# A change to a kernel

A Trainium2 kernel in Tile. Each change is traced through the code before it is run; then its result is given, and at the end why.

## The inputs

From the reference program:

~~~python
D_MODEL = 2048
BATCH = 1
SEQ = 128
DEPTH = 2
DEC_BATCH = 1
DEC_SEQ = 256
PAST_LEN = 128
GRID_W = 64
N_FNO_LAYERS = (DEPTH + 1) // 2
N_SSD_LAYERS = DEPTH // 2
FNO_WIDTH = 2 * D_MODEL
FNO_GROUPS = 16
FNO_GROUP_DIM = FNO_WIDTH // FNO_GROUPS
SSD_WIDTH = 2 * D_MODEL
SSD_HEAD_DIM = 64
SSD_HEADS = SSD_WIDTH // SSD_HEAD_DIM
SSD_GROUPS = 8
SSD_D_STATE = 128
SSD_CONV_W = 5
SSD_CONV_DIM = SSD_WIDTH + 2 * SSD_GROUPS * SSD_D_STATE
SSD_IN_DIM = SSD_WIDTH + SSD_CONV_DIM + 2 * SSD_HEADS
CHUNK = 128
DEEPNORM_ALPHA = (2 * DEPTH) ** 0.25
DEEPNORM_BETA = (8 * DEPTH) ** -0.25
LN_EPS = 1e-5
kernel_name = "fnet_ssd_hybrid_diffusion_step"
_drawn_inputs = setup_inputs
def setup_inputs(seed: int = 0) -> dict:
    key = jax.random.key(seed)
    ks = jax.random.split(key, 24)
    f32 = jnp.float32
    nrm = lambda k, s, sc: jax.random.normal(k, s, f32) * sc
    dt0 = jnp.exp(jax.random.uniform(ks[14], (N_SSD_LAYERS, 2, SSD_HEADS), f32,
                                     math.log(1e-3), math.log(1e-1)))
    return {
        "x_prompt": nrm(ks[0], (BATCH, SEQ, D_MODEL), 1.0),
        "x_sample": nrm(ks[1], (DEC_BATCH, DEC_SEQ, D_MODEL), 1.0),
        "state_ssd_ctx": nrm(ks[2], (DEC_BATCH, N_SSD_LAYERS, 2, SSD_HEADS, SSD_HEAD_DIM, SSD_D_STATE), 0.1),
        "c": nrm(ks[3], (DEC_BATCH, D_MODEL), 1.0),
        "c_ctx": nrm(ks[4], (D_MODEL,), 1.0),
        "w_ada": nrm(ks[5], (DEPTH, D_MODEL, 3 * D_MODEL), 0.5 * D_MODEL ** -0.5),
        "b_ada": nrm(ks[6], (DEPTH, 3 * D_MODEL), 0.02),
        "ln_g": 1.0 + nrm(ks[7], (DEPTH, D_MODEL), 0.02),
        "ln_b": nrm(ks[8], (DEPTH, D_MODEL), 0.02),
        "fno_w_in": nrm(ks[9], (N_FNO_LAYERS, D_MODEL, 2 * FNO_WIDTH), D_MODEL ** -0.5),
        "fno_w_out": nrm(ks[10], (N_FNO_LAYERS, FNO_WIDTH, D_MODEL), DEEPNORM_BETA * FNO_WIDTH ** -0.5),
        "ssd_w_in": nrm(ks[11], (N_SSD_LAYERS, D_MODEL, SSD_IN_DIM), D_MODEL ** -0.5),
        "ssd_conv_w": nrm(ks[12], (N_SSD_LAYERS, SSD_CONV_W, SSD_CONV_DIM), SSD_CONV_W ** -0.5),
        "ssd_conv_b": nrm(ks[13], (N_SSD_LAYERS, SSD_CONV_DIM), 0.02),
        "ssd_dt_bias": dt0 + jnp.log(-jnp.expm1(-dt0)),
        "ssd_a_log": jnp.log(jax.random.uniform(ks[15], (N_SSD_LAYERS, 2, SSD_HEADS), f32, 1.0, 16.0)),
        "ssd_d": 1.0 + nrm(ks[16], (N_SSD_LAYERS, SSD_HEADS), 0.1),
        "ssd_norm_w": 1.0 + nrm(ks[17], (N_SSD_LAYERS, SSD_WIDTH), 0.02),
        "ssd_w_out": nrm(ks[18], (N_SSD_LAYERS, SSD_WIDTH, D_MODEL), DEEPNORM_BETA * SSD_WIDTH ** -0.5),
    }
def setup_inputs(seed=0):
    import zlib
    import numpy as np
    out = dict(_drawn_inputs(seed))
    spreads = {}
    factors = {'state_ssd_ctx': 4.463, 'ssd_d': 8.0, 'ssd_norm_w': 8.0}
    for name, (base, spread) in spreads.items():
        noise = np.random.default_rng([zlib.crc32(name.encode()), seed]).standard_normal(out[name].shape)
        drawn = base * np.exp(spread * noise) if base else spread * noise
        out[name] = __import__('jax').numpy.asarray(drawn.astype(out[name].dtype))
    for name, factor in factors.items():
        out[name] = (out[name] * factor).astype(out[name].dtype)
    return out
~~~

## The kernel

This version passes the check below. Parts that the changes do not touch are left out, as marked.

~~~python
# ... lines 1 to 4 stand in the diff
from concourse import mybir
F32 = mybir.dt.float32
F32R = mybir.dt.float32r
AF = mybir.ActivationFunctionType
ALU = mybir.AluOpType
PSUM = bass.MemoryType.PSUM
DRAM = bass.MemoryType.DRAM
D = 2048
# ... lines 13 to 19 stand in the diff
NEG = -float(2.0 ** 100)
LTINY = 60.0 * math.log(2.0)
class Builder:
    def __init__(self, tc, a):
        self.tc, self.nc, self.a = tc, tc.nc, a
# ... lines 25 to 31 stand in the diff
        self.n += 1
        return f"{s}_{self.n}"
    def bank(self):
        return self.pps.tile([128, 512], F32, tag="ps", name=self.nm("ps"))
    def slot(self, pool, tag, dt=F32, shape=(128, T)):
        return pool.tile(list(shape), dt, tag=tag, name=self.nm(tag))
    def split(self, src, pool, tagh, tagl, n):
        nc = self.nc
        hi = pool.tile([128, n], F32R, tag=tagh, name=self.nm(tagh))
        lo = pool.tile([128, n], F32R, tag=tagl, name=self.nm(tagl))
        self.split_to(src, hi, lo)
        return hi, lo
    def split_to(self, src, hi, lo):
        self.nc.scalar.copy(hi, src)
        self.nc.vector.tensor_tensor(lo, src, hi.bitcast(F32), op=ALU.subtract)
    def unit(self, src):
        if self.pre:
# ... lines 49 to 59 stand in the diff
            next(self.adaq, None)
        return out
    def pop(self):
        if self.pend:
# ... lines 64 to 72 stand in the diff
        n = len(terms)
        for i, (lh, ll, rh, rl) in enumerate(terms):
            nc.tensor.matmul(out, lh, rh, start=start and i == 0, stop=False)
            nc.tensor.matmul(out, lh, rl, start=False, stop=False)
            nc.tensor.matmul(out, ll, rh, start=False, stop=stop and i == n - 1)
    def const(self, name, pool, shape, rounded=False):
        t = pool.tile(list(shape), F32, tag="c_" + name, name="c_" + name)
        self.nc.sync.dma_start(t, self.a[name])
        return t
    def run(self):
        tc = self.tc
        with tc.tile_pool(name="cst", bufs=1) as self.pc, tc.tile_pool(
            name="raw", bufs=4
        ) as self.praw, tc.tile_pool(name="hl", bufs=3) as self.phl, tc.tile_pool(
            name="hp", bufs=32
        ) as self.ph, tc.tile_pool(
            name="pps", bufs=8, space=PSUM
        ) as self.pps, tc.tile_pool(
            name="drm", bufs=1, space=DRAM
        ) as self.pd:
            self.setup()
            self.layer0()
            self.layer1()
    def setup(self):
        nc, pc, pd = self.nc, self.pc, self.pd
        self.ident = self.const("ident", pc, (128, 128))
# ... lines 99 to 103 left out
        self.cT = pc.tile([128, KT, 2], F32, tag="cT", name="cT")
        nc.sync.dma_start(self.cT, self.a["cT"])
        nc.scalar.activation(self.cT, self.cT, AF.Silu)
        self.mod = [pc.tile([128, KT, 4], F32, tag=f"mod{i}", name=f"mod{i}") for i in range(2)]
        self.xres = [pd.tile([128, D], F32, tag=f"xres{i}", name=f"xres{i}") for i in range(3)]
# ... lines 109 to 111 left out
    def newton_start(self, pool, var, n, tg="", eng=None):
        eng = eng or self.nc.vector
        v, y, q = (pool.tile([128, n], F32, tag=x + tg, name=self.nm(x)) for x in ("rv", "ry", "rq"))
        eng.tensor_scalar(v, var, EPS, None, op0=ALU.add)
        self.nc.scalar.activation(q, v, AF.Sqrt)
        return v, y, q, eng
    def newton_end(self, vyq):
# ... lines 119 to 122 left out
        eng.tensor_scalar(q, q, -0.5, 1.5, op0=ALU.mult, op1=ALU.add)
        eng.tensor_tensor(y, y, q, op=ALU.mult)
        return y
    def newton_rstd(self, pool, var, n, tg="", eng=None):
        return self.newton_end(self.newton_start(pool, var, n, tg, eng))
    def norm(self, pool, x, out):
# ... lines 129 to 137 left out
        for i in range(2):
            c = slice(1024 * i, 1024 * i + 1024)
            nc.scalar.activation(out[:, c], x[:, c], AF.Identity, bias=nb[:, 0:1], scale=rstd[:, 0:1])
    def to_hT(self, pool, xs, kts, mod, hT):
        nc = self.nc
        for kt in kts:
            ps = self.bank()
            for t in range(3):
                nc.tensor.transpose(ps[:, 128 * t : 128 * t + 128], xs[t][:, 128 * kt : 128 * kt + 128], self.ident)
            hm = pool.tile([128, T], F32, tag="hm", name=self.nm("hm"), bufs=3)
            nc.vector.tensor_scalar(hm[:, 0:128], ps[:, 0:128], mod[:, kt, 2:3], mod[:, kt, 0:1], op0=ALU.mult, op1=ALU.add)
            nc.scalar.activation(hm[:, 128:T], ps[:, 128:T], AF.Identity, bias=mod[:, kt, 1:2], scale=mod[:, kt, 3:4])
            hT[kt] = self.split(hm, self.ph, "h", "h", T)
    def arr1_unit(self, bank, t, lhs, unit, kt0, first, last):
        nc = self.nc
        wh, wl = unit
        c = slice(128 * t, 128 * t + 128)
        for i in range(2):
            rh, rl = wh[:, 512 * i : 512 * i + 512], wl[:, 512 * i : 512 * i + 512]
            lh, ll = lhs(kt0 + i)
            nc.tensor.matmul(bank, lh[:, c], rh, start=first and i == 0, stop=False)
            nc.tensor.matmul(bank, lh[:, c], rl, start=False, stop=False)
            nc.tensor.matmul(bank, ll[:, c], rh, start=False, stop=last and i == 1)
    def arr1_chunk(self, banks, lhs, src, nk, tail=0):
        held = []
        ts = sorted(banks) if isinstance(banks, dict) else range(3)
        for kp in range(nk):
            u = self.unit(src[kp])
            lhs(2 * kp), lhs(2 * kp + 1)
            if kp >= nk - tail:
                held.append((kp, u))
                continue
            for t in ts:
                self.arr1_unit(banks[t], t, lhs, u, 2 * kp, kp == 0, kp == nk - 1)
        for t in ts:
            for kp, u in held:
                self.arr1_unit(banks[t], t, lhs, u, 2 * kp, kp == 0, kp == nk - 1)
    def arr2_tile(self, src, hT):
        nc = self.nc
        ps = self.bank()
        o = ps[:, 0:T]
        for half in range(2):
            wh, wl = self.unit(src[half])
            if half == 1:
                self.pop()
            for i in range(8):
                kt = 8 * half + i
                c = slice(128 * i, 128 * i + 128)
                hh, hl = hT[kt]
                nc.tensor.matmul(o, wh[:, c], hh, start=kt == 0, stop=False)
                nc.tensor.matmul(o, wh[:, c], hl, start=False, stop=False)
                nc.tensor.matmul(o, wl[:, c], hh, start=False, stop=kt == KT - 1)
        return o
    def layer0(self):
# ... lines 192 to 251 stand in the diff
                ps2[:, 0:8].rearrange("p (k t c) -> p k t c", t=2, c=2),
                bada[:, 2 * e : 2 * e + 2, :].unsqueeze(3).to_broadcast([128, 2, 2, 2]),
                op=ALU.add,
            )
            nc.vector.tensor_scalar(mq[:, :, 2:4], mq[:, :, 2:4], 1.0, None, op0=ALU.add)
        def load_x(t):
            x = pool.tile([128, D], F32, tag=f"x{t}", name=f"x{t}")
            nc.sync.dma_start(x, a["xin"][t])
            if t:
                for s in range(4):
                    c = slice(512 * (s % 2), 512 * (s % 2) + 512)
                    ps = self.bank()
                    if s < 2:
                        nc.tensor.matmul(ps, ohr[:, 128 * t - 128 : 128 * t], posr[:, c], start=True, stop=True)
                    else:
                        nc.tensor.matmul(ps, ohc, posc[:, c], start=True, stop=True)
                    xc = x[:, 512 * s : 512 * s + 512]
                    nc.vector.tensor_tensor(xc, xc, ps, op=ALU.add)
            xn = pool.tile([128, D], F32, tag=f"xn{t}", name=f"xn{t}")
# ... lines 271 to 281 stand in the diff
            units = ada(e)
            for i in range(9):
                try:
                    next(units)
                except StopIteration as stop:
                    m8 = stop.value
                    break
                if e == 0 and i in (0, 2, 4):
                    raw_x.append(load_x(i // 2))
                if e and i == 0:
# ... lines 292 to 306 stand in the diff
        hi = pool.tile([128, n], F32R, tag=name + "h", name=name + "h")
        lo = pool.tile([128, n], F32R, tag=name + "l", name=name + "l")
# ... lines 309 to 315 stand in the diff
        ks1 = self.rconst("dfts1", pool, 512)
        ks = (ks0, ks1)
# ... lines 318 to 333 stand in the diff
                hi = pool.tile([128, 2, 2, 128], F32R, tag="eoh", name=self.nm("eoh"), bufs=3)
                lo = pool.tile([128, 2, 2, 128], F32R, tag="eol", name=self.nm("eol"), bufs=3)
                nc.scalar.copy(hi, f)
                nc.vector.tensor_tensor(lo, f, hi.bitcast(F32), op=ALU.subtract)
                eo.append((hi, lo))
            sz, EO = [], []
            for i in range(4):
                m = 4 * j + i
                if i == 2:
                    for gg in range(2):
                        EO.append(self.token_dft(pool, eo, gg, kp_, ks))
                zp = self.arr2_tile(a["wz"][m], hT)
                t = pool.tile([128, T], F32, tag="sz", name=self.nm("sz"), bufs=4)
                nc.scalar.activation(t, zp, AF.Silu)
                sz.append(t)
            for i in range(4):
                m = 4 * j + i
                (eh, el), (oh, ol) = EO[i // 2]
                py = self.bank()
                ce = slice(128 * (i % 2), 128 * (i % 2) + 128)
                co = slice(256 + 128 * (i % 2), 384 + 128 * (i % 2))
                self.mm3(
# ... lines 356 to 362 stand in the diff
        nc = self.nc
        A, B, C = self.bank(), self.bank(), self.bank()
        E = [(eo[t][0][:, 0, gg], eo[t][1][:, 0, gg]) for t in range(3)]
        O = [(eo[t][0][:, 1, gg], eo[t][1][:, 1, gg]) for t in range(3)]
        def seg(k, lo, hi):
            return k[0][:, lo:hi], k[1][:, lo:hi]
        self.mm3(A[:, 0:256], [E[0] + seg(kp_, 0, 256)])
        self.mm3(A[:, 256:512], [E[1] + seg(ks[0], 0, 256), E[2] + seg(ks[1], 0, 256)])
        self.mm3(B[:, 0:256], [O[0] + seg(kp_, 128, 384)])
        self.mm3(B[:, 256:512], [O[1] + seg(ks[0], 256, 512), O[2] + seg(ks[1], 256, 512)])
        self.mm3(C[:, 0:256], [O[1] + seg(ks[0], 0, 256), O[2] + seg(ks[1], 0, 256)])
        eh = pool.tile([128, T], F32R, tag="EO", name=self.nm("EO"), bufs=8)
        el = pool.tile([128, T], F32R, tag="EO", name=self.nm("EO"), bufs=8)
        nc.scalar.copy(eh, A[:, 128:512])
        nc.vector.tensor_tensor(el, A[:, 128:512], eh.bitcast(F32), op=ALU.subtract)
        of = pool.tile([128, T], F32, tag="of", name=self.nm("of"), bufs=1)
        nc.scalar.copy(of, B[:, 128:512])
        nc.vector.tensor_copy(of[0:1, 0:128], B[0:1, 0:128])
        nc.vector.tensor_copy(of[0:1, 128:T], C[0:1, 0:256])
        oh = pool.tile([128, T], F32R, tag="EO", name=self.nm("EO"), bufs=8)
        ol = pool.tile([128, T], F32R, tag="EO", name=self.nm("EO"), bufs=8)
        nc.scalar.copy(oh, of)
        nc.vector.tensor_tensor(ol, of, oh.bitcast(F32), op=ALU.subtract)
        return (eh, el), (oh, ol)
    def ada_stream(self, pool):
# ... lines 388 to 390 left out
        for v in range(4):
            for hf in range(2):
# ... lines 393 to 399 left out
                for kt in range(KT if vh < 7 else KT - GK):
                    w = pool.tile([128, 1024], F32, tag="rawa", name=self.nm("wada"), bufs=2)
                    nc.sync.dma_start(w, a["wada1"][vh, kt])
                    for c in range(2):
                        nc.vector.scalar_tensor_tensor(acc[c], w, self.cT[:, kt, c : c + 1], acc[c], op0=ALU.mult, op1=ALU.add)
                    if kt == KT - 1 and vh < 7:
                        for c in range(2):
                            hi, lo = self.split(acc[c], self.phl, "whi", "wlo", 1024)
                            for s in range(2):
                                row = pool.tile([1, 512], F32, tag="arow", name=self.nm("arow"))
                                ps = self.bank()
                                k = slice(512 * s, 512 * s + 512)
                                nc.tensor.matmul(ps, onesr, hi[:, k], start=True, stop=False)
                                nc.tensor.matmul(ps, onesr, lo[:, k], start=False, stop=True)
                                nc.scalar.copy(row, ps[0:1, :])
# ... lines 415 to 417 left out
    def mod1_cols(self, pool):
# ... lines 419 to 424 left out
        ps = self.bank()
        nc.tensor.transpose(ps[:, 0:64], rows, self.ident[0:64, 0:64])
        m = self.mod[1]
        nc.scalar.copy(m, ps[:, 0:64].rearrange("p (j k) -> p k j", j=4))
        nc.vector.tensor_scalar(m[:, :, 2:4], m[:, :, 2:4], 1.0, None, op0=ALU.add)
    def out_proj(self, pool, lhs, w, xres, layer, vgate, rms):
# ... lines 431 to 434 left out
        def load_gate(n):
            cs = slice(512 * n, 512 * n + 512)
            gate[n] = pool.tile([128, 2, 512], F32, tag="gb", name=self.nm("gb"), bufs=2)
            for c in range(2):
                nc.gpsimd.dma_start(gate[n][:, c, :], self.modrow[vgate][c : c + 1, cs].to_broadcast([128, 512]))
        def evac(n, t, bank):
            cs = slice(512 * n, 512 * n + 512)
            tm = pool.tile([128, 512], F32, tag="tm", name=self.nm("tm"), bufs=1)
            gt = gate[n][:, min(t, 1), :]
            if rms is None:
                nc.vector.tensor_tensor(tm, bank, gt, op=ALU.mult)
            else:
                nc.vector.scalar_tensor_tensor(tm, bank, rs[:, t : t + 1], gt, op0=ALU.mult, op1=ALU.mult)
            nc.vector.tensor_tensor(r[t][:, cs], r[t][:, cs], tm, op=ALU.add)
            nc.vector.bn_stats(st[t][:, n, :], r[t][:, cs])
        for n in range(2):
            load_gate(n)
            banks = [self.bank() for _ in range(3)]
            self.arr1_chunk(banks, lhs, w[n], 16)
            if n == 0:
                for t in range(3):
                    nc.sync.dma_start(r[t], xres[t])
                    nc.vector.tensor_scalar(r[t], r[t], ALPHA, None, op0=ALU.mult)
                rs = rms() if rms is not None else None
            for t in range(3):
                evac(n, t, banks[t])
        load_gate(2)
        banks = [self.bank() for _ in range(3)]
        first = self.bank()
        for kp in range(16):
            u = self.unit(w[2][kp])
            for t in range(3):
                self.arr1_unit(banks[t], t, lhs, u, 2 * kp, kp == 0, kp == 15)
            self.arr1_unit(first, 0, lhs, self.unit(w[3][kp]), 2 * kp, kp == 0, kp == 15)
        load_gate(3)
        for _ in self.adaq:
# ... lines 471 to 473 left out
        for k, (row, hf) in enumerate([(0, 0), (1, 0), (0, 1), (1, 1)]):
            p, tg, nb = (self.pa, "rawa", 2) if layer == 0 and k > 1 else (pool, f"gain{k}", 1)
            t = p.tile([128, 1024], F32, tag=tg, name=self.nm("gain"), bufs=nb)
# ... lines 477 to 479 left out
        for t in range(3):
            evac(2, t, banks[t])
        evac(3, 0, first)
        xn = {0: self.post_norm(pool, r[0], st[0], gain, 0, layer)}
        banks = {t: self.bank() for t in (1, 2)}
        self.arr1_chunk(banks, lhs, w[3], 16, 3)
        if layer == 0:
            return self.close0(pool, evac, banks, r, st, gain, xn)
        for t in (1, 2):
            evac(3, t, banks[t])
            self.post_norm(pool, r[t], st[t], gain, t, layer)
    def close0(self, pool, evac, banks, r, st, gain, xn):
        tc, nc = self.tc, self.nc
        halves = [slice(1024 * i, 1024 * i + 1024) for i in range(2)]
        hm, mv, nt, rstd = {}, {}, {}, {}
        st2 = {t: pool.tile([128, 4, 6], F32, tag=f"st2{t}", name=self.nm("st2")) for t in (1, 2)}
        def start(t):
            evac(3, t, banks[t])
# ... lines 498 to 500 left out
        def scale(t, hf):
            x = r[t][:, halves[hf]]
            nc.vector.scalar_tensor_tensor(x, x, mv[t][:, 0:1], gain[0, hf], op0=ALU.subtract, op1=ALU.mult)
        def shift(t, hf):
            x = r[t][:, halves[hf]]
            nc.vector.scalar_tensor_tensor(x, x, rstd[t][:, 0:1], gain[1, hf], op0=ALU.mult, op1=ALU.add)
        def junk():
            return pool.tile([128, 1024], F32, tag="gb", name=self.nm("junk"), bufs=2)
# ... lines 509 to 511 left out
        with tc.manual_schedule(engines={mybir.EngineType.DVE, mybir.EngineType.Activation, mybir.EngineType.Pool}):
# ... lines 513 to 523 left out
            nc.gpsimd.tensor_scalar(mean, s1[:, 0, 0:1], s1[:, 0, 1:2], -1.0 / D, op0=ALU.add, op1=ALU.mult)
# ... lines 525 to 531 left out
            nc.gpsimd.tensor_scalar(var, s1[:, 2, 0:1], s1[:, 2, 1:2], 1.0 / D, op0=ALU.add, op1=ALU.mult)
# ... lines 533 to 539 left out
            x1 = [self.pa.tile([128, 1024], F32, tag="rawa", name=self.nm("xn"), bufs=2) for _ in range(2)]
# ... lines 541 to 552 left out
            pre = [self.unit(self.a["wi"][0][0])]
# ... lines 554 to 557 left out
            nc.vector.tensor_scalar(x2[1], r[2][:, halves[1]], mv2[:, 0:1], y2[:, 0:1], op0=ALU.subtract, op1=ALU.mult)
# ... lines 559 to 562 left out
            hi = {}
            for kt in range(KT + 1):
                if kt == 5:
                    pre.append(self.unit(self.a["wi"][0][1]))
                if kt < KT - 5:
                    t2.send(1)
                if kt < KT:
                    hi[kt] = self.slot(self.ph, "h", F32R)
                    nc.scalar.copy(hi[kt], hm[kt])
                if kt:
                    lo = self.slot(self.ph, "h", F32R)
                    nc.vector.tensor_tensor(lo, hm[kt - 1], hi[kt - 1].bitcast(F32), op=ALU.subtract)
                    self.hT[kt - 1] = hi[kt - 1], lo
# ... lines 576 to 579 left out
    def hm_tile(self, t, xn, hm):
        nc, mod = self.nc, self.mod[1]
        c = slice(128 * t, 128 * t + 128)
        s, b = (2, 0) if t == 0 else (3, 1)
        ps4 = []
        for k4 in range(4):
            ps4.append(self.bank())
# ... lines 587 to 590 left out
        for kt in range(KT):
            if t == 0:
                hm[kt] = self.pg.tile([128, T], F32, tag="g", name=self.nm("hm"))
            q = 128 * (kt % 4)
            p = ps4[kt // 4][:, q : q + 128]
            if t and kt // 4 % 2 == 0:
                nc.vector.tensor_scalar(hm[kt][:, c], p, mod[:, kt, s : s + 1], mod[:, kt, b : b + 1], op0=ALU.mult, op1=ALU.add)
# ... lines 598 to 602 left out
    def last_gate(self, pool):
        nc, a = self.nc, self.a
        ps = self.bank()
        rows = [slice(32 * s, 32 * s + 2) for s in range(2)]
        for kt in range(KT - GK, KT):
            p, tg = (self.praw, "raw") if kt < KT - GK + 4 else (self.phl, ("whi", "wlo")[kt % 2])
            w = p.tile([128, 1024], F32, tag=tg, name=self.nm("wg"))
            nc.sync.dma_start(w, a["wada1"][7, kt])
            for s in range(2):
                nc.tensor.matmul(ps[rows[s], :], self.cT[:, kt, :], w[:, 512 * s : 512 * s + 512], start=kt == KT - GK, stop=False)
        for c in range(2):
            for s in range(2):
                nc.tensor.matmul(ps[rows[s], :], self.pick[:, 1 - c : 3 - c], self.gacc[c][:, 512 * s : 512 * s + 512], start=False, stop=c == 1)
        def evac():
            b = pool.tile([34, 512], F32, tag="tm", name="grow", bufs=1)
            for s in range(2):
                nc.scalar.copy(b[rows[s], :], ps[rows[s], :])
                nc.sync.dma_start(self.modrow[3][:, 1024 + 512 * s : 1536 + 512 * s], b[rows[s], :])
        return evac
    def post_norm(self, pool, r, st, gain, t, layer):
# ... lines 623 to 627 left out
        for hf in range(2):
            c = slice(1024 * hf, 1024 * hf + 1024)
            x = r[:, c]
            nc.vector.scalar_tensor_tensor(x, x, mv[:, 0:1], gain[0, hf], op0=ALU.subtract, op1=ALU.mult)
            nc.vector.scalar_tensor_tensor(x, x, rstd[:, 0:1], gain[1, hf], op0=ALU.mult, op1=ALU.add)
            if layer == 1:
                nc.sync.dma_start(a["y"][t][:, c], x)
            elif t == 2:
# ... lines 636 to 638 left out
                junk = pool.tile([128, 1024], F32, tag="gb", name=self.nm("junk"), bufs=2)
# ... lines 640 to 643 left out
        halves = [slice(1024 * i, 1024 * i + 1024) for i in range(2)]
        out = [r[:, c] for c in halves]
        if t:
            tgs, nb = (("rawa", "rawa"), 2) if t == 1 else (("acc0", "acc1"), 1)
            out = [self.pa.tile([128, 1024], F32, tag=tg, name=self.nm("xn"), bufs=nb) for tg in tgs]
        if t == 2:
# ... lines 650 to 655 left out
            nc.vector.tensor_scalar(out[1], r[:, halves[1]], mv[:, 0:1], rstd[:, 0:1], op0=ALU.subtract, op1=ALU.mult)
            return out
        mean, var, sq = st2[:, 1, 0:1], st2[:, 1, 1:2], st2[:, 2, 0:2]
        nc.gpsimd.tensor_scalar(mean, st2[:, 0, 0:1], st2[:, 0, 1:2], -1.0 / D, op0=ALU.add, op1=ALU.mult)
        for hf in range(2):
            junk = pool.tile([128, 1024], F32, tag="gb", name=self.nm("junk"), bufs=2)
            nc.scalar.activation(junk, r[:, 1024 * hf : 1024 * hf + 1024], AF.Square, bias=mean, accum_out=sq[:, hf : hf + 1])
        nc.gpsimd.tensor_scalar(var, sq[:, 0:1], sq[:, 1:2], 1.0 / D, op0=ALU.add, op1=ALU.mult)
# ... lines 664 to 669 left out
    def layer1(self):
        tc, nc, a = self.tc, self.nc, self.a
        with tc.tile_pool(name="sqp", bufs=1, side="right", reuse_waits="tile") as psq:
            sqa = psq.tile([128, T], F32, tag="sqa", name="sqa")
            nc.gpsimd.memset(sqa, 0.0)
            nw = self.const("nw", psq, (128, 32))
            with tc.tile_pool(name="l1", bufs=1, reuse_waits="tile") as pool:
                self.ssd(pool, sqa)
            with tc.tile_pool(name="l1o", bufs=1, reuse_waits="tile") as pool:
                ghl = {}
                def lhs(i):
                    if i in ghl:
                        return ghl[i]
                    gr = self.praw.tile([128, 1024], F32, tag="raw", name=self.nm("gr"))[:, 0:T]
                    nc.sync.dma_start(gr, self.gbuf[i])
                    if i < 16:
                        hi, lo = self.slot(self.ph, "h", F32R), self.slot(self.ph, "h", F32R)
                    else:
                        hi = pool.tile([128, T], F32R, tag="ghl", name=self.nm("ghl"), bufs=32)
                        lo = pool.tile([128, T], F32R, tag="ghl", name=self.nm("ghl"), bufs=32)
                    nc.scalar.activation(hi, gr, AF.Copy, scale=nw[:, i : i + 1])
                    nc.vector.scalar_tensor_tensor(lo, gr, nw[:, i : i + 1], hi.bitcast(F32), op0=ALU.mult, op1=ALU.subtract)
                    ghl[i] = (hi, lo)
                    return ghl[i]
                def rms():
                    ps = self.bank()
                    for t in range(3):
                        nc.tensor.matmul(ps[:, 2 * t : 2 * t + 2], sqa[:, 128 * t : 128 * t + 128], self.ones, start=True, stop=True)
                    v = pool.tile([128, 3], F32, tag="rmsv", name="rmsv")
                    nc.vector.tensor_scalar(v, ps[:, 0:6].rearrange("p (t c) -> p t c", c=2)[:, :, 0], 1.0 / W, None, op0=ALU.mult)
                    return self.newton_rstd(pool, v, 3)
                self.out_proj(pool, lhs, a["wo1"], self.x1res, 1, 3, rms)
    def dt_stage(self, pool, tp):
        nc, a, hT = self.nc, self.a, self.hT
        dtb = self.const("dtb", pool, (128, 2))
# ... lines 705 to 709 left out
        nc.scalar.copy(win, wraw)
# ... lines 711 to 714 left out
        ps = self.arr2_tile(a["wi"][0], hT)
        xd, p, q, e, dt = (tmp(x) for x in ("xd", "p", "q", "e", "dt"))
        nc.scalar.activation(xd, ps, AF.Identity, bias=dtb[:, 0:1])
        av = tp.tile([128, 1], F32, tag="av", name="av")
        def softplus0():
# ... lines 720 to 724 left out
            nc.vector.tensor_scalar(p, e, 2.0, None, op0=ALU.add)
            nc.vector.reciprocal(q, p)
        def softplus1():
# ... lines 728 to 730 left out
            for k in (15, 13, 11):
                nc.vector.scalar_tensor_tensor(p, p, 1.0 / k, q, op0=ALU.add, op1=ALU.mult)
        def softplus2():
            for k in (9, 7, 5, 3):
                nc.vector.scalar_tensor_tensor(p, p, 1.0 / k, q, op0=ALU.add, op1=ALU.mult)
            nc.vector.tensor_scalar(e, e, 2.0, None, op0=ALU.mult)
            nc.vector.scalar_tensor_tensor(p, p, 1.0, e, op0=ALU.add, op1=ALU.mult)
            nc.vector.scalar_tensor_tensor(dt, xd, 0.0, p, op0=ALU.max, op1=ALU.add)
            nc.vector.tensor_scalar(e, dt, av[:, 0:1], None, op0=ALU.mult)
        def log_dt():
            nc.vector.tensor_scalar(q, dt, float(2.0 ** -60), None, op0=ALU.max)
            nc.scalar.activation(q, q, AF.Ln)
            nc.vector.tensor_scalar(xd, xd, LTINY, 0.0, op0=ALU.add, op1=ALU.min)
            nc.vector.tensor_tensor(q, q, xd, op=ALU.add)
# ... lines 745 to 750 left out
    def dt_rest(self, pool, tp, st, tmp, trif, win, dt, q, e):
        nc = self.nc
        pt = self.bank()
# ... lines 754 to 756 left out
        nc.scalar.copy(daT, pt[:, 0:T])
        yield
        pa = self.bank()
        c0, c1, c2 = slice(0, 128), slice(128, 256), slice(256, 384)
        F, B = slice(0, 64), slice(64, 128)
        tf, on, tb = trif[:, 0, :], trif[:, 1, :], trif[:, 2, :]
# ... lines 763 to 774 left out
        nc.scalar.copy(acs, pa[:, 0:T])
        v = tmp("v")
        nc.vector.tensor_tensor(v, q, acs, op=ALU.subtract)
# ... lines 778 to 784 left out
        for x, hi, lo in ((acs, ah, al), (v, vh, vl)):
            nc.scalar.copy(hi, x)
            nc.vector.tensor_tensor(lo, x, hi.bitcast(F32), op=ALU.subtract)
        yield
        pw = self.bank()
        nc.tensor.transpose(pw[:, 0:128], ws, self.ident)
        wtok = pool.tile([128, 128], F32, tag="wtok", name="wtok")
        nc.scalar.copy(wtok, pw[:, 0:128])
        bias = self.const("kbias", pool, (128, 2))
        R, L = {}, {}
        st.update(wtok=wtok, R=R, L=L)
        for d in range(2):
            if d == 1:
                yield
            for qd in range(2):
                w4 = win[:, 2 * d + qd, :]
                for (dst, hi, lo, j0, bc, tg) in ((R, ah, al, 0, 0, "R"), (L, vh, vl, 16, 1, "L")):
                    pr = self.bank()
                    nc.tensor.matmul(pr[:, 0:T], w4[:, 24 - j0 : 152 - j0], hi, start=True, stop=False)
                    nc.tensor.matmul(pr[:, 0:T], w4[:, 16 - j0 : 144 - j0], lo, start=False, stop=True)
                    t = pool.tile([128, T], F32R, tag=f"{tg}{d}{qd}", name=f"{tg}{d}{qd}")
                    nc.scalar.activation(t, pr[:, 0:T], AF.Identity, bias=bias[:, bc : bc + 1])
                    dst[d, qd] = t
    def ssd(self, pool, sqa):
        tc, nc, a, hT = self.tc, self.nc, self.a, self.hT
        with tc.tile_pool(name="ssdw", bufs=1, side="right", reuse_waits="tile") as wp:
            st = self.dt_stage(pool, wp)
            self.groups(pool, wp, sqa, st)
    def groups(self, pool, wp, sqa, st):
        nc, a, hT = self.nc, self.a, self.hT
        ind = self.const("ind", pool, (128, 6))
        masks = [self.const("maskf", pool, (128, 128)), self.const("maskb", pool, (128, 128))]
# ... lines 817 to 819 left out
        nc.scalar.copy(sel, kr)
        cw = self.const("convw", pool, (128, 48, 6))
        dsk = self.const("dsk", pool, (128, 32))
# ... lines 823 to 849 left out
        for g in range(8):
# ... lines 851 to 853 left out
            for i in range(6):
                ps = self.arr2_tile(a["wi"][1 + 10 * g + i], hT)
                cb = cbuf[ci % NB]
                ci += 1
                nc.scalar.copy(cb[:, 2:130], ps[:, 0:128])
                nc.scalar.copy(cb[:, 132:388], ps[:, 128:T])
# ... lines 860 to 862 left out
                for k in (0, 1, 3, 4):
                    nc.vector.scalar_tensor_tensor(acc, cb[:, k : k + 386], w[:, k : k + 1], acc, op0=ALU.mult, op1=ALU.add)
                nc.scalar.activation(xbc[:, i, 0:128], acc[:, 0:128], AF.Silu)
                nc.scalar.activation(xbc[:, i, 128:T], acc[:, 130:386], AF.Silu)
                self.pop()
# ... lines 868 to 871 left out
            for i in range(4):
                ps = self.arr2_tile(a["wi"][7 + 10 * g + i], hT)
                nc.scalar.copy(zs[:, i, :], ps)
                if i == 3:
                    nc.scalar.activation(zs, zs, AF.Silu)
                self.pop()
        while pend:
            self.pop()
    def ssd_pieces(self, pool, wp, g, xbc, zs, s0, Kx, dts, masks, sel, dsk, sqa):
        nc, a = self.nc, self.a
        q, gi = g // 4, g % 4
        rows = slice(32 * gi, 32 * gi + 32)
        st = {}
        def prep0():
            Bt, Ct = xbc[:, 4, :], xbc[:, 5, :]
            p1, p2 = self.bank(), self.bank()
# ... lines 888 to 892 left out
            nc.scalar.copy(cbt[:, 0:2, :], p2[:, 0:256])
            nc.scalar.copy(cbt[:, 2:6, :], p1)
            st["cb"] = cbt
            st["xt"] = wp.tile([128, 4, 3, 128], F32, tag="xt", name=self.nm("xt"), bufs=1)
        def prep1(i0):
            def f():
                for i in (i0, i0 + 1):
                    p = self.bank()
                    for t in range(3):
                        nc.tensor.transpose(p[:, 128 * t : 128 * t + 128], xbc[:, i, 128 * t : 128 * t + 128], self.ident)
                    nc.scalar.copy(st["xt"][:, i], p[:, 0:T])
            return f
        blocks = [(0, 0, (0, 1), 0), (1, 1, (0, 1), 2), (1, 2, (0,), 3), (2, 1, (1,), 4), (2, 2, (0, 1), 5)]
        def expo(hh, bi):
            def f():
                ms = st.setdefault(("m", hh), {})
                for (sc, lc, dirs, cbi) in blocks[bi : bi + 1]:
                    es = []
                    for d in dirs:
                        p = self.bank()
# ... lines 913 to 921 left out
                        if sc == lc:
                            nc.vector.tensor_tensor(
# ... lines 924 to 926 left out
                                op=ALU.add,
# ... lines 928 to 933 left out
                    if len(es) == 2:
                        nc.gpsimd.tensor_tensor(es[0], es[0], es[1], op=ALU.add)
# ... lines 936 to 943 left out
        def ypiece(hp):
            def f():
                ms, xt = st["m", hp // 2], st["xt"]
                R = dts["R"]
                py = self.bank()
# ... lines 949 to 958 left out
                po, pe = self.bank(), self.bank()
                for d in range(2):
                    k = slice(256 * d, 256 * d + 256)
# ... lines 962 to 968 left out
                nc.vector.scalar_tensor_tensor(y, xbc[:, hp, :], dsk[:, ct : ct + 1], py[:, 0:T], op0=ALU.mult, op1=ALU.add)
                nc.gpsimd.tensor_tensor(ee[:, 0], ee[:, 0], ee[:, 1], op=ALU.add)
                nc.vector.tensor_tensor(y[:, 128:T], y[:, 128:T], ee[:, 0], op=ALU.add)
# ... lines 972 to 974 left out
                nc.gpsimd.tensor_tensor(sqa, sqa, sq, op=ALU.add)
                nc.gpsimd.dma_start(self.gbuf[ct], y)
            return f
        def states(d):
            def f():
# ... lines 980 to 987 left out
                p = self.bank()
# ... lines 989 to 997 left out
                nc.scalar.copy(so, p)
# ... lines 999 to 1001 left out
        return (
            [prep0, prep1(0), prep1(2)]
            + ex[0]
            + [ex[1][0], ypiece(0), ypiece(1)]
            + ex[1][1:]
            + [states(0), ypiece(2), ypiece(3), states(1)]
        )
def _pos_parts():
    f = np.float32
    dim = D // 2
    omega = (f(1.0) / (f(10000.0) ** (np.arange(dim // 2, dtype=f) / f(dim / 2)))).astype(f)
    def sc(pos):
        ang = pos.astype(f)[:, None] * omega[None, :]
        return np.concatenate([np.sin(ang), np.cos(ang)], axis=-1).astype(f)
    return sc(np.arange(4)), sc(np.arange(64))
def _shape_constants():
    f = np.float32
    c = {}
    c["posr"], c["posc"] = _pos_parts()
    tk = np.arange(256)
# ... lines 1022 to 1032 stand in the diff
        th = 2.0 * np.pi * ((i[:, None] * i[None, :]) % n) / n
        return np.cos(th) / np.sqrt(n), np.sin(th) / np.sqrt(n)
    cp, sp = dft(128)
    c["dftp"] = np.concatenate([sp, cp, sp], 1).astype(f)
    cs, ss = dft(256)
    both = np.concatenate([cs, ss], 1).astype(f)
    c["dfts0"], c["dfts1"] = both[:128].copy(), both[128:].copy()
    alt = np.where(np.arange(256) % 2 == 0, 1.0, -1.0)
    ce, co = cs[:128].copy(), -ss[:128]
    ce[0] = (1.0 + alt) / 32.0
    co[0] = (1.0 - alt) / 32.0
    c["dftc"] = np.concatenate([ce, co], 1).astype(f)
    i = np.arange(128)
    le = (i[:, None] <= i[None, :]).astype(f)
    c["tri"] = np.stack([le, np.ones((128, 128), f), le.T], 1)
    c["maskf"] = np.where(i[:, None] <= i[None, :], 0.0, NEG).astype(f)
    c["maskb"] = np.where(i[:, None] >= i[None, :], 0.0, NEG).astype(f)
    win = np.zeros((128, 4, 152), f)
    for d in range(2):
        for q in range(2):
            for gi in range(4):
# ... lines 1054 to 1056 left out
    kb = np.zeros((128, 2), f)
# ... lines 1058 to 1060 left out
    ind = np.zeros((128, 6), f)
# ... lines 1062 to 1064 left out
    sel = np.zeros((128, 4, 2, 64), f)
# ... lines 1066 to 1071 left out
def layout(x_prompt, x_sample, state_ssd_ctx, c, c_ctx, w_ada, b_ada, ln_g, ln_b, fno_w_in,
# ... lines 1073 to 1077 left out
    o["cT"] = cc(np.stack([c_ctx, c[0]], -1).reshape(KT, 128, 2).transpose(1, 0, 2))
    w = w_ada[0][:, : 2 * D].reshape(4, 4, 128, 2, 8, 256)
    o["wada0"] = cc(w.transpose(4, 3, 0, 2, 1, 5)).reshape(8, 2, 4, 128, 1024)
    o["badaT"] = cc(b_ada[0][: 2 * D].reshape(2, KT, 128).transpose(2, 1, 0))
    vs = [(0, 2), (1, 0), (1, 1), (1, 2)]
    o["wada1"] = cc(np.stack([w_ada[l][:, v * D : v * D + D].reshape(KT, 128, 2, 1024).transpose(2, 0, 1, 3) for l, v in vs])).reshape(8, KT, 128, 1024)
    o["bada1"] = cc(np.stack([b_ada[l][v * D : v * D + D] for l, v in vs])).reshape(8, 1024)
    o["ln"] = cc(np.stack([ln_g[0], ln_b[0], ln_g[1], ln_b[1]]))
# ... lines 1086 to 1094 left out
    o["wu"] = arr1(wi[:, :W][:, cols], 8)
# ... lines 1096 to 1100 left out
    order = [np.arange(dc, dc + 128)]
    for g in range(8):
        order += [xc + 512 * g + np.arange(512), bc + 128 * g + np.arange(128), cn + 128 * g + np.arange(128), zc + 512 * g + np.arange(512)]
    o["wi"] = arr2(wi[:, np.concatenate(order)])
    cw = np.concatenate([ssd_conv_w[0], ssd_conv_b[0][None]], 0)
    order = []
    for g in range(8):
        order += [512 * g + np.arange(512), W + 128 * g + np.arange(128), W + 1024 + 128 * g + np.arange(128)]
    o["convw"] = cc(cw[:, np.concatenate(order)].reshape(6, 48, 128).transpose(2, 1, 0))
    o["dtb"] = cc(np.stack([ssd_dt_bias[0].reshape(128), ssd_a_log[0].reshape(128)], -1))
# ... lines 1111 to 1117 left out
def kernel(**inputs):
    import concourse.bacc as bacc
    from concourse.bass_utils import run_bass_kernel_spmd
# ... lines 1121 to 1136 left out
~~~

## The check

Each version is built for the chip and then run in the instruction-level simulator with its race detector on. The run must end, and the outputs must be finite and agree with the reference within bounds. A version can fail by a data race, a semaphore race, a deadlock, NaN or inf, wrong values, a read of memory that it has not written, or a refusal by the build. The simulator fills memory that was never written with NaN and refuses most reads of bytes that still belong to an earlier tile. Tile gives a tile its slot at its first write; tiles of one tag take their slots in the order in which the code first writes them, while other ready work may be reordered; a deadlock over slots is found when the kernel is built. The race detector takes semaphore waits and drains, with what follows from them, as order. Queue order serves between TensorE's matmuls and transposes, except in the row-tile case below; on another engine it does not order a compute instruction's write after an earlier compute instruction's read, whatever the distance. It also counts as data races, when nothing orders them, two engines on one PSUM bank and 32-partition quadrant, reads included; two matmuls from different row tiles of one tiling mode into one bank and quadrant; and two Pool instructions in which different Q7 cores both read or both write the same 16 partitions, the cores being counted from each operand's start partition. A wait on an engine's compute instruction covers its earlier compute instructions. Most reads of SBUF or PSUM bytes last written under another tensor's name are refused, padding included.

## Change 1, to the kernel above

~~~diff
--- before.py
+++ after.py
@@ -1,4 +1,5 @@
 import math
+from contextlib import ExitStack
 import numpy as np
 import concourse.bass as bass
 import concourse.tile as tile
@@ -13,7 +14,9 @@
 KT = 16
 W = 4096
 GK = 8
-HX = 3
+XR = 4
+UJ = 4
+RF, RW = 0.7, 0.85
 T = 384
 ALPHA = 4.0 ** 0.25
 EPS = 1e-5
@@ -25,7 +28,7 @@
         self.n = 0
         self.rate = self.debt = 0.0
         self.adaq = iter(())
-        self.xraw, self.alt = None, False
+        self.xraw, self.alt = None, 3
         self.pend = []
         self.pre = []
     def nm(self, s):
@@ -49,11 +52,7 @@
             return self.pre.pop(0)
         raw = self.rawt("raw")
         self.nc.sync.dma_start(raw, src)
-        if self.xraw is not None and self.alt:
-            out = [self.xraw.tile([128, 1024], F32R, tag=tg, name=self.nm(tg), bufs=HX) for tg in ("xwhi", "xwlo")]
-            self.split_to(raw, *out)
-        else:
-            out = self.split(raw, self.phl, "whi", "wlo", 1024)
+        out = self.split(raw, self.phl, "whi", "wlo", 1024)
         self.debt += self.rate
         while self.debt >= 1.0:
             self.debt -= 1.0
@@ -64,9 +63,9 @@
             self.pend.pop(0)()
     def rawt(self, nm):
         if self.xraw is not None:
-            self.alt = not self.alt
-            if self.alt:
-                return self.xraw.tile([128, 1024], F32, tag="xraw", name=self.nm(nm), bufs=4)
+            self.alt = (self.alt + 1) % (XR + 4)
+            if self.alt >= 4:
+                return self.xraw.tile([128, 1024], F32, tag="xraw", name=self.nm(nm), bufs=XR)
         return self.praw.tile([128, 1024], F32, tag="raw", name=self.nm(nm))
     def mm3(self, out, terms, start=True, stop=True):
         nc = self.nc
@@ -192,60 +191,75 @@
         tc, nc, a = self.tc, self.nc, self.a
         hT = [None] * KT
         self.hT = hT
+        stack = ExitStack()
+        self.pu = pu = stack.enter_context(tc.tile_pool(name="up", bufs=UJ, side="right", reuse_waits="tile"))
         with tc.tile_pool(name="head", bufs=1, reuse_waits="tile") as pool:
             self.xraw = pool
-            u01 = self.head(pool, hT)
+            u = self.head(pool, hT)
             self.xraw = None
-        with tc.tile_pool(name="gp", bufs=34, side="right", reuse_waits="tile") as pg:
+        with stack, tc.tile_pool(name="gp", bufs=18, side="right", reuse_waits="tile") as pg:
             self.pg = pg
             with tc.tile_pool(name="ada", bufs=1, reuse_waits="tile") as pa:
                 self.pa = pa
                 self.adaq = self.ada_stream(pa)
                 with tc.tile_pool(name="l0a", bufs=1, reuse_waits="tile") as pool:
-                    self.rate = 0.85
-                    g = self.fnet(pool, pg, hT, u01)
+                    self.rate = RF
+                    g = self.fnet(pool, pg, hT, u)
                 with tc.tile_pool(name="l0b", bufs=1, reuse_waits="tile") as pool:
-                    ghl = {}
+                    ghl, four = {}, []
                     def lhs(i):
                         if i not in ghl:
-                            p, tg = (self.ph, "h") if i < 16 else (pg, "g")
-                            ghl[i] = self.split(g[i], p, tg, tg, T)
+                            if i < 16:
+                                hi, lo = (self.slot(self.ph, "h", F32R) for _ in range(2))
+                            elif i < 24 or i == 31:
+                                hi, lo = (self.slot(pg, "g", F32R) for _ in range(2))
+                            else:
+                                if not four:
+                                    u = pu.tile([128, 4, T], F32R, tag="u", name=self.nm("ghl4"))
+                                    four.extend(u[:, k, :] for k in range(4))
+                                hi, lo = four.pop(0), four.pop(0)
+                            self.split_to(g[i], hi, lo)
+                            ghl[i] = hi, lo
                         return ghl[i]
-                    self.rate = 0.6
+                    self.rate = RW
                     self.out_proj(pool, lhs, a["wo0"], [a["xin"][0]] + self.xres[1:], 0, 0, None)
                     self.rate = 0.0
     def head(self, pool, hT):
         tc, nc, a = self.tc, self.nc, self.a
-        silP = pool.tile([128, KT, 132], F32R, tag="silP", name="silP")
-        nc.vector.memset(silP.bitcast(F32), 0.0)
-        nc.scalar.copy(silP[:, :, 4:6], self.cT)
-        nc.vector.tensor_tensor(silP[:, :, 6:8], self.cT, silP.bitcast(F32)[:, :, 4:6], op=ALU.subtract)
+        sil = pool.tile([128, KT, 32], F32, tag="sil", name="sil")
+        nc.vector.memset(sil, 0.0)
+        nc.vector.tensor_copy(sil[:, :, 0:2], self.cT)
         bada = self.const("badaT", pool, (128, KT, 2))
-        comb = self.const("comb", pool, (8, 4))
+        comb = self.const("comb", pool, (128, 2))
         posr = self.const("posr", pool, (4, 1024))
         posc = self.const("posc", pool, (64, 1024))
         ohr = self.const("ohr", pool, (4, 256))
         ohc = self.const("ohc", pool, (64, 128))
         xs = []
         def ada(e):
-            ps = self.bank()[:, 0:256]
+            ps = self.bank()
             for typ in range(2):
                 for un in range(4):
-                    wh, wl = self.unit(a["wada0"][e, typ, un])
+                    w = self.rawt("wada")
+                    nc.sync.dma_start(w, a["wada0"][e, typ, un])
                     for i in range(4):
-                        kt = 4 * un + i
-                        lh = silP[:, kt, 4 - 4 * typ : 132 - 4 * typ]
-                        c = slice(256 * i, 256 * i + 256)
-                        nc.tensor.matmul(ps, lh, wh[:, c], start=typ == 0 and kt == 0, stop=False)
-                        nc.tensor.matmul(ps, lh, wl[:, c], start=False, stop=typ == 1 and kt == KT - 1)
+                        nc.tensor.matmul(
+                            ps[32 * i : 32 * i + 32, 256 * typ : 256 * typ + 256],
+                            sil[:, 4 * un + i, :],
+                            w[:, 256 * i : 256 * i + 256],
+                            start=un == 0,
+                            stop=un == 3,
+                        )
                     yield
-            m8 = pool.tile([8, 256], F32, tag="m8", name=self.nm("m8"), bufs=2)
-            nc.scalar.copy(m8, ps[0:8, :])
+            m8 = pool.tile([128, 512], F32, tag="m8", name=self.nm("m8"), bufs=2)
+            nc.scalar.copy(m8, ps)
             return m8
         def columns(e, m8):
             ps2 = self.bank()
             for i in range(2):
-                nc.tensor.matmul(ps2[:, 4 * i : 4 * i + 4], m8[:, 128 * i : 128 * i + 128], comb, start=True, stop=True)
+                for typ in range(2):
+                    o, k = 4 * i + 2 * typ, 256 * typ + 128 * i
+                    nc.tensor.matmul(ps2[:, o : o + 2], m8[:, k : k + 128], comb, start=True, stop=True)
             mq = self.mod[0][:, 2 * e : 2 * e + 2, :]
             nc.vector.tensor_tensor(
                 mq.rearrange("p k (t c) -> p k t c", t=2),
@@ -271,11 +285,27 @@
             self.norm(pool, x, xn)
             xs.append(xn)
             return x
-        banks = [[self.bank() for _ in range(3)] for _ in range(2)]
-        def useg(e, j):
-            u = self.unit(a["wu"][j, e])
+        U = [self.pu.tile([128, 3, 512], F32, tag="u", name=self.nm("u")) for _ in range(UJ)]
+        held = {}
+        def useg(j, k, last):
+            if j not in held:
+                held[j] = [self.bank() for _ in range(3)], k
+            banks, k0 = held[j]
+            u = self.unit(a["wu"][j, k])
             for t in range(3):
-                self.arr1_unit(banks[j][t], t, lambda kt: hT[kt], u, 2 * e, e == 0, e == 7)
+                self.arr1_unit(banks[t], t, lambda kt: hT[kt], u, 2 * k, k == k0, last)
+            if last:
+                del held[j]
+                for t in range(3):
+                    if k0 == 0:
+                        nc.scalar.copy(U[j][:, t, :], banks[t])
+                    else:
+                        nc.vector.tensor_tensor(U[j][:, t, :], banks[t], U[j][:, t, :], op=ALU.add)
+        order = []
+        for k in range(0, 8, 2):
+            order += [(0, k, False), (1, k, False), (0, k + 1, True), (1, k + 1, True)]
+            for j in range(2, UJ):
+                order += [(j, k, False), (j, k + 1, True)]
         raw_x = []
         m8 = None
         for e in range(8):
@@ -292,15 +322,15 @@
                     columns(e - 1, m8)
                 if e and i == 1:
                     self.to_hT(pool, xs, range(2 * e - 2, 2 * e), self.mod[0], hT)
-                if e and i % 4 == 3:
-                    useg(e - 1, i // 4)
-            if e in (3, 4):
-                nc.gpsimd.dma_start(self.xres[e - 2], raw_x[e - 2])
+                if e and i in (2, 4, 5, 7) and order[0][1] < e:
+                    useg(*order.pop(0))
         columns(7, m8)
         self.to_hT(pool, xs, range(14, 16), self.mod[0], hT)
-        for j in range(2):
-            useg(7, j)
-        return banks
+        while order:
+            useg(*order.pop(0))
+        for t in (1, 2):
+            nc.gpsimd.dma_start(self.xres[t], raw_x[t])
+        return U
     def rconst(self, name, pool, n):
         t = self.praw.tile([128, 1024], F32, tag="raw", name=self.nm("dftraw"))[:, 0:n]
         self.nc.sync.dma_start(t, self.a[name])
@@ -309,7 +339,7 @@
         self.nc.scalar.copy(hi, t)
         self.nc.vector.tensor_tensor(lo, t, hi.bitcast(F32), op=ALU.subtract)
         return hi, lo
-    def fnet(self, pool, pg, hT, u01):
+    def fnet(self, pool, pg, hT, U):
         nc, a = self.nc, self.a
         kp_ = self.rconst("dftp", pool, 384)
         ks0 = self.rconst("dfts0", pool, 512)
@@ -318,16 +348,16 @@
         kc = self.rconst("dftc", pool, 512)
         g = [None] * 32
         for j in range(8):
-            if j < 2:
-                banks = u01[j]
-            else:
+            if j >= UJ:
                 banks = [self.bank() for _ in range(3)]
                 self.arr1_chunk(banks, lambda kt: hT[kt], a["wu"][j], 8)
             eo = []
             for t in range(3):
-                pv = banks[t].rearrange("p (g h d) -> p g h d", g=2, h=2)
-                u2 = pool.tile([128, 2, 128], F32, tag="of", name=self.nm("u2"), bufs=1)
-                nc.scalar.copy(u2, pv[:, :, 1, :])
+                pv = (U[j][:, t, :] if j < UJ else banks[t]).rearrange("p (g h d) -> p g h d", g=2, h=2)
+                u2 = pv[:, :, 1, :]
+                if j >= UJ:
+                    u2 = pool.tile([128, 2, 128], F32, tag="of", name=self.nm("u2"), bufs=1)
+                    nc.scalar.copy(u2, pv[:, :, 1, :])
                 f = pool.tile([128, 2, 2, 128], F32, tag="eof", name=self.nm("eof"), bufs=1)
                 nc.vector.tensor_tensor(f[:, 0], pv[:, :, 0, :], u2, op=ALU.add)
                 nc.vector.tensor_tensor(f[:, 1], pv[:, :, 0, :], u2, op=ALU.subtract)
@@ -356,7 +386,12 @@
                     py[:, 0:T],
                     [(kc[0][:, ce], kc[1][:, ce], eh, el), (kc[0][:, co], kc[1][:, co], oh, ol)],
                 )
-                g[m] = pg.tile([128, T], F32, tag="g", name=self.nm("g"))
+                if m < 16:
+                    g[m] = self.slot(pg, "g")
+                else:
+                    if i == 0:
+                        g4 = self.pu.tile([128, 4, T], F32, tag="u", name=self.nm("g4"))
+                    g[m] = g4[:, i, :]
                 nc.vector.tensor_tensor(g[m], py[:, 0:T], sz[i], op=ALU.mult)
         return g
     def token_dft(self, pool, eo, gg, kp_, ks):
@@ -1022,11 +1057,9 @@
     c["ohr"] = (np.arange(4)[:, None] == tk[None, :] // 64).astype(f)
     c["ohc"] = (np.arange(64)[:, None] == tk[None, :128] % 64).astype(f)
     c["ident"] = np.eye(128, dtype=f)
-    comb = np.zeros((8, 4), f)
-    for typ in range(2):
-        for cond in range(2):
-            comb[4 * typ + cond, 2 * typ + cond] = 1.0
-            comb[4 * typ + 2 + cond, 2 * typ + cond] = 1.0
+    comb = np.zeros((128, 2), f)
+    for cond in range(2):
+        comb[cond::32, cond] = 1.0
     c["comb"] = comb
     def dft(n):
         i = np.arange(n)
~~~

### Trace

1. Hunks in the diff's order.
   - The import adds `ExitStack`. `HX` goes; `XR = 4`, `UJ = 4`, `RF`, `RW` come.
   - `unit` always splits into `phl` tags `whi`/`wlo`; the `xwhi`/`xwlo` tiles go.
   - `rawt` uses a counter modulo 8 over `xraw` (4 buffers) and `raw` (4 buffers).
   - `layer0` opens `up` (`bufs=UJ`, right side) before `head`. `gp` shrinks from 34 to 18. `lhs` places its split pairs in `h`, `g` or four-slice tiles of `up`.
   - `head` replaces `silP` by an F32 `sil` [128,16,32], and `comb` becomes [128,2]. `ada` writes four partition strips of one bank, and `m8` is [128,512]. `columns` does four N=2 matmuls.
   - `useg` gathers partial sums into four `U` tiles [128,3,512], in a new `order`.
   - `fnet` reads `U[j]` for j < 4, and `g[m]` for m >= 16 becomes a slice of a `g4` tile in `up`.
   - The host `comb` table is rebuilt.

2. `ada`. `ps[32 * i : 32 * i + 32, 256 * typ : 256 * typ + 256]` takes K = 128, M = 32, N = 256, all F32. Trip typ=0, un=0 uses kt = 0..3 on strips 0..3 with `start=True`; un=1 uses kt = 4..7; un=3 uses kt = 12..15 with `stop=True`. Does `start` at typ=1 destroy typ=0? The Trainium skill's PSUM page says that the flag clears bits, not data, over the bank on the quadrants written. Columns 0:256 are complete by then and no later matmul adds to them, so their data stay. The strips are column tiles over all rows, not different row tiles. The `scalar.copy(m8, ps)` reads 128 by 512 elements, all of them written. `sil` is zeroed and then columns 0:2 are filled from `cT`, so rows 32i+2 onwards are finite zeros.

3. `columns`. `comb[cond::32, cond] = 1.0` selects rows cond, 32+cond, 64+cond, 96+cond, the four partial sums of one condition. For i=1, typ=1 the offset is o=6 and k=384; the view `(k t c)` with t=2, c=2 puts k=1, t=1 at 6. The index agrees. `wada0` is laid out as (e, typ, un, 128, i, 256), so kt = 4·un+i holds. Each of the four matmuls is its own group on its own columns, so clearing bits costs nothing.

4. `useg` order. At k=0: (0,0), (1,0), (0,1,last), (1,1,last), (2,0), (2,1,last), (3,0), (3,1,last). Is `hT` ready? At e=1, `to_hT` at i=1 makes kt 0,1; (0,0) runs at i=2 and (1,0) at i=4; (0,1) fails `order[0][1] < e`. At e=2, kt 2,3 exist and (0,1), (1,1), (2,0), (2,1) run. At e=3: (3,0), (3,1), (0,2), (1,2), with kt 4,5 made at i=1. At e=7: (3,4), (3,5), (0,6), (1,6). That is 2 + 6·4 = 26 entries; the remaining 6 follow the last `to_hT`. All 32 are served.

5. Banks. At most j=0 and j=1 are open together: 6 banks. One `ada` bank and one passing bank (`columns`, `to_hT`) make 8. Entries for j=2 come only after both are evacuated. `load_x` runs at e=0, when none is held. Could the 8 lock? The `ada` bank is released by the `m8` copy and the passing bank by its VectorE or ScalarE readers, neither waiting on a later bank. This closes.

6. `U` contents. `k0 == 0` copies PSUM into `U[j]`; k0 = 2, 4, 6 add PSUM to it in place. The first write of each [128,512] part precedes its first read. The vector instruction has one PSUM tensor and one SBUF tensor, which is legal.

7. Space. `up` takes 4 × 6144 = 24576 bytes per partition. In `head`, the removed `xwhi`/`xwlo` freed 6 × 4096 = 24576, and `sil` saves 6400 against 2048 more for `m8`. In the rest, `gp` loses 16 × 1536 = 24576. Both balance or shrink.

8. `rawt`. `alt` starts at 3, so the first four calls give 4..7 (`xraw`), then 0..3 (`raw`), four buffers each. Each raw tile is released by its split or by its `ada` matmuls. This closes.

9. `up` in `fnet`. U0..U3 fill the four slots. For j=0..3, `u2` and the two `f` operations read `U[j]`, after which it is free. For j=4..7, i=0 creates one `g4` tile: A holds g[16..19], B g[20..23], C g[24..27], D g[28..31]. Four slots, four tiles; no wait fails here, since the U tiles are last read earlier.

10. `lhs` in `out_proj`. `arr1_chunk` calls `lhs(2 * kp), lhs(2 * kp + 1)`, so i runs 0..31 in order. For i < 16 it uses 32 `h` slots, released by the last `hT` readers. `g` starts with g[0..15] in 16 of 18 slots, freed as they are split. For i = 16..23 it takes 16 `g` slots and releases A after i=19 and B after i=23. Does `up` suffice for i = 24..30?
    - i=24: `four` is empty, a tile P is made and takes A's slot; i=25 uses P's other two slices.
    - i=26: Q takes B's slot; i=27 completes Q. C is now fully read and free.
    - i=28: R takes C's slot; i=29 completes R.
    - i=30: `four` is empty again, so S is made. The slots hold P, Q, R and D.

11. Can S get a slot? Its first write is the `scalar.copy(hi, src)` of `split_to(g[30], hi, lo)`, and `g[30]` is `g4[:, 2, :]` of D. D is released only after all its readers, including that copy, the following subtract and the split of g[31]. So the copy waits for a slot that only its own completion can help to free.

12. Could P, Q or R free a slot instead? They sit in `ghl`, which `return ghl[i]` serves again for n = 1, 2 and 3, so their last readers are the w[3] matmuls. Those matmuls, and the n=0 matmul for i=30, come after S. Could reordering help? Splitting g[31] early into `g` (its two slots exist: 16+2 = 18) still leaves g[30] unread in D. Could another slot exist? `bufs=UJ` is 4 and the U tiles are gone, so no. The cycle stands on every schedule.

13. Remaining places. `xres` DMAs move after the loop and read `raw_x[1]`, `raw_x[2]`, which nothing overwrites after `load_x` in the printed lines. `ExitStack` closes `up` after `gp`, in stack order on the right side. The `g4` slices are written by `tensor_tensor` before they are read.

14. Weighing. Arithmetic, banks and space close. The `up` pool does not: S needs D's slot while S's own first write reads D. It is independent of timing, and a deadlock over slots is found at build. The forecast is a deadlock in the schedule of the first `out_proj`, at i=30.

Verdict before the run: it deadlocks (chance of passing: 4 in 100).

### Result

The version deadlocked.

~~~text
DeadlockException: Deadlock detected!
Tile gb_1295_7187 (needed by I-7188, InstDMACopy from kernel.py::474) is waiting for a slot of tag 'gb' of pool 'l0b' (bufs=2); all of that tag's slots are held by gb_1090_6113, gb_1224_6723.
Tile ghl4_1218_6680 (needed by I-6681, InstTensorCopy from kernel.py::48) is waiting for a slot of tag 'u' of pool 'up' (bufs=4); all of that tag's slots are held by g4_1080_6077, ghl4_1192_6553, ghl4_1197_6586, ghl4_1201_6615.
Tile acc_1326_7300 (needed by I-7302, InstMemset from kernel.py::431) is waiting for a slot of tag 'acc0' of pool 'ada' (bufs=1); all of that tag's slots are held by acc_1231_6735.
Tile acc_1327_7301 (needed by I-7304, InstMemset from kernel.py::431) is waiting for a slot of tag 'acc1' of pool 'ada' (bufs=1); all of that tag's slots are held by acc_1232_6736.
Tile wada_1336_7350 (needed by I-7351, InstDMACopy from kernel.py::437) is waiting for a slot of tag 'rawa' of pool 'ada' (bufs=2); all of that tag's slots are held by wada_1328_7306, wada_1332_7322.
Tile whi_1305_7224 (needed by I-7226, InstTensorCopy from kernel.py::48) is waiting for a slot of tag 'whi' of pool 'hl' (bufs=3); all of that tag's slots are held by whi_1203_6640, whi_1289_7149, whi_1301_7196.
Tile ps_1298_7192 (needed by I-7216, InstMatmult from kernel.py::157) is waiting for a slot of tag 'ps' of pool 'pps' (bufs=8); all of that tag's slots are held by ps_1091_6116, ps_1092_6117, ps_1093_6118, ps_1225_6726, ps_1226_6727, ps_1227_6728, ps_1296_7190, ps_1297_7191.
Tile raw_1333_7344 (needed by I-7345, InstDMACopy from kernel.py::54) is waiting for a slot of tag 'raw' of pool 'raw' (bufs=4); all of that tag's slots are held by raw_1304_7222, raw_1320_7270, raw_1323_7294, raw_1329_7316.
If the tiles on a line above must be live at the same time, raise bufs= for their tag or give some of them another tag.
  line 1163, in kernel: with tile.TileContext(nc) as tc:
~~~

## Trying a fix

Steps 10 to 12 found this fault. The `ghl4_1218_6680` line is S at i=30: its write by the copy at `kernel.py::48` waits while `g4_1080_6077` (D) and `ghl4_1192_6553`, `ghl4_1197_6586`, `ghl4_1201_6615` (P, Q, R) fill tag 'u'. `g[30]` and `g[31]` must leave D before that write.

~~~diff
--- before.py
+++ after.py
@@ -210,4 +210,10 @@
                     def lhs(i):
                         if i not in ghl:
+                            if i == 30:
+                                gr = self.praw.tile([128, 1024], F32, tag="raw", name=self.nm("gr"))
+                                for k in range(2):
+                                    gk = gr[:, T * k : T * k + T]
+                                    nc.vector.tensor_copy(gk, g[30 + k])
+                                    g[30 + k] = gk
                             if i < 16:
                                 hi, lo = (self.slot(self.ph, "h", F32R) for _ in range(2))
~~~

The two F32 copies fill 768 of 1024 columns of a rotating `raw` slot and are D's last readers, so S gets D's slot. No pool grows. The new holder is released by the splits of i=30 and i=31, and earlier raw tiles depend on neither, so it should add no cycle. The later use of `g` by `hm` again waits only for w[3] matmuls. What remains is a second fault the build deadlock hid, in the strip matmuls or the `U` sums. Chance of passing: 84 in 100.

The patched version passed the check.

The pass confirms the cause: with `g[30]` and `g[31]` copied out, S gets D's slot, and no hidden second fault shows on this check (no chip run). It cures the fault and keeps the change. It gives up part of the `raw` rotation while the copies live, and adds two copies. The cause's "must leave D" is too strong: a fifth `up` slot would also serve, if space allowed.

## Why change 1 failed

By Tile's rule in the check's description, a tile gets its slot at its first write; and Tile gives a slot back only after its tile's last use, which for D is a read. Before the change each `g[m]` was its own tile among 34 slots, and from index 16 on each split freed one slot of that pool while taking two. At index 31 the pairs needed 32 slots in all, and 33 were there for them: the 31 of the tiles split before and the 2 that no `g[m]` had taken. So no first write waited for its own source.

On a chip. The build stops while the instructions are being ordered, so no program exists and nothing reaches a chip.

The trace in hindsight. The forecast was right, and by the real cause: steps 10 to 12 decided it. The counts of steps 4, 5 and 7 also hold: 26 `useg` entries inside the loop and 6 after, 8 banks at the peak, 24576 bytes on each side of the `up` exchange.

Step 13 rests partly on left-out lines for `raw_x`. The failing build stopped before any value was computed, so it did not test that, nor steps 2 to 6 as run values. The patched version keeps those lines, and its pass settles them for the simulator.

To carry over. When a change packs several values into one pool tile and reuses that pool for results computed from them, count the long-lived results that are placed before the last packed tile is fully read, and check that the release of the slot that each new tile needs does not depend on that new tile's own first write, either because that write reads the old tile or because a reader of the old tile comes only after it.
